# A change to a kernel

A Trainium2 kernel in raw Bass. Each change is traced through the code before it is run; then its result is given, and at the end why.

## The inputs

From the reference program:

~~~python
D_MODEL = 1024
BATCH = 1
SEQ = 512
DEPTH = 2
DEC_BATCH = 1
DEC_SEQ = 64
PAST_LEN = 128
CHUNK = 64
Q_BLOCK = 128
DSA_Q_BLOCK = 32
NORM_EPS = 1e-6
SUBLN_EPS = 1e-5
N_EVEN = (DEPTH + 1) // 2
N_ODD = DEPTH // 2
MLA_HEADS = 8
MLA_NOPE = 128
MLA_ROPE = 64
MLA_V = 128
Q_LORA = 384
KV_LORA = 256
ROPE_THETA = 10000.0
MLA_SCALE = (MLA_NOPE + MLA_ROPE) ** -0.5
DIFF_HEADS = 8
DIFF_DIM = 64
DIFF_SCALE = DIFF_DIM ** -0.5
DIFF_QK = DIFF_HEADS * 2 * DIFF_DIM
DSA_HEADS = 8
DSA_DIM = 128
DSA_W = DSA_HEADS * DSA_DIM
DSA_SCALE = DSA_DIM ** -0.5
IDX_HEADS = 8
IDX_DIM = 64
IDX_SCALE = IDX_DIM ** -0.5 * IDX_HEADS ** -0.5
DSA_TOPK = 256
NUM_BUCKETS = 32
MAX_DISTANCE = 128
REL_HEADS = 8
D_FF = -(-8 * D_MODEL // (3 * 256)) * 256
IN_EVEN = Q_LORA + KV_LORA + MLA_ROPE + 3 * DIFF_QK
SPLIT_EVEN = [Q_LORA, Q_LORA + KV_LORA, Q_LORA + KV_LORA + MLA_ROPE,
              Q_LORA + KV_LORA + MLA_ROPE + DIFF_QK, Q_LORA + KV_LORA + MLA_ROPE + 2 * DIFF_QK]
~~~

The reference program's inputs, by name, type and shape:

~~~text
x_prompt: float32 [1, 512, 1024]
x_sample: float32 [1, 64, 1024]
cache_mla_ckv: float32 [1, 1, 128, 256]
cache_mla_kpe: float32 [1, 1, 128, 64]
cache_diff_k: float32 [1, 1, 128, 8, 128]
cache_diff_v: float32 [1, 1, 128, 8, 128]
cache_dsa_k: float32 [1, 1, 128, 8, 128]
cache_dsa_v: float32 [1, 1, 128, 8, 128]
cache_dsa_kidx: float32 [1, 1, 128, 64]
g_attn_even: float32 [1, 1024]
w_in_even: float32 [1, 1024, 3776]
g_q_lora: float32 [1, 384]
w_q_up: float32 [1, 384, 1536]
g_kv_lora: float32 [1, 256]
w_kv_up: float32 [1, 256, 2048]
lambda_q1: float32 [1, 64]
lambda_k1: float32 [1, 64]
lambda_q2: float32 [1, 64]
lambda_k2: float32 [1, 64]
g_diff_subln: float32 [1, 128]
w_out_even: float32 [1, 2048, 1024]
g_attn_odd: float32 [1, 1024]
w_in_odd: float32 [1, 1024, 3656]
w_out_odd: float32 [1, 1024, 1024]
rel_bias_table: float32 [32, 8]
g_ffn: float32 [2, 1024]
w_gate: float32 [2, 1024, 2816]
w_up: float32 [2, 1024, 2816]
w_down: float32 [2, 2816, 1024]
g_final: float32 [1024]
~~~

## The kernel

This version passes the check below. Parts that the changes do not touch are left out, as marked.

~~~python
import math
from contextlib import ExitStack
import numpy as np
import concourse.bass as bass
from concourse import mybir
F32 = mybir.dt.float32
F32R = mybir.dt.float32r
BF16 = mybir.dt.bfloat16
ALU = mybir.AluOpType
ACT = mybir.ActivationFunctionType
P = 128
D = 1024
DT = D // P
SEQ, DEC, PAST = 512, 64, 128
CHUNK = 64
NT = SEQ + DEC
HALF = NT // 2
NK = NT + PAST
KHALF = NK // 2
QT = SEQ // P
TOK_TILES = QT + 1
NORM_EPS, SUBLN_EPS = 1e-6, 1e-5
HEADS = 8
HD = 128
Q_LORA, KV_LORA, ROPE = 384, 256, 64
QLT, KLT = Q_LORA // P, KV_LORA // P
# ... lines 27 to 30 left out
IDX_DIM = 64
# ... lines 32 to 38 left out
PARTS = (12, 10)
# ... lines 40 to 46 stand in the diff
REL = SEQ + P
# ... lines 48 to 54 left out
    def at(self, *name):
        return self.index[name]
    def made(self, *name):
        return self.index[name] + 1
def kind_of(h):
    return ("mla", "diff", "dsa")[h // HEADS]
LAYER_HEADS = (range(0, 16), range(16, 24))
ALL_HEADS = range(24)
# ... lines 63 to 77 left out
def build(nc, a, outs, scratch):
    units, acc, tr, sc, jobs = Order(), Order(), Order(), Order(), Order()
    unit_cols, unit_end = {}, {}
# ... lines 81 to 83 left out
        unit_cols[name] = cols
        unit_end[name] = end
# ... lines 86 to 111 left out
        for half in range(2):
# ... lines 113 to 172 left out
        for part, n in enumerate(PARTS):
# ... lines 174 to 233 left out
    unit_dmas = {n: 1 for n in units.names}
    unit_dmas[("kp",)] = 2
    unit_dmas[("ks",)] = 4
    for n in units.names:
        if n[0] == "pe":
# ... lines 239 to 248 stand in the diff
            turned.add(*n)
    def hidden_made(layer, part):
        return FT * layer + sum(PARTS[:part + 1])
    ctx = ExitStack()
    with ctx:
        base = (nc.sbuf_base + 63) // 64 * 64
        cursor = [base]
        def at(name, shape, dt, offset):
            return nc.alloc_sbuf_tensor_at(name, shape, dt, offset=offset)
        def size(shape, dt):
            n = int(np.prod(shape[1:])) * (2 if dt == BF16 else 4)
            return (n + 31) // 32 * 32
        def sb(name, shape, dt=F32):
            off = cursor[0]
            cursor[0] += size(shape, dt)
            return at(name, shape, dt, off)
        def overlay(start, *specs):
            out = []
            for name, shape, dt in specs:
                out.append(at(name, shape, dt, start))
                start += size(shape, dt)
# ... lines 270 to 278 stand in the diff
        IDN, ONES = sb("IDN", [P, P]), sb("ONES", [P, P])
        IDB = sb("IDB", [P, P], BF16)
        MROW, MONE = sb("MROW", [P, P], BF16), sb("MONE", [P, CHUNK], BF16)
        NG = 5 * DT + QLT + KLT + 1
        GV = sb("GV", [P, NG])
        GSUB = sb("GSUB", [P, 1])
# ... lines 285 to 292 stand in the diff
        PTh, PTl = sb("PTh", [P, QT, SEQ], F32R), sb("PTl", [P, QT, SEQ], F32R)
        PSh, PSl = sb("PSh", [P, 2, DEC], F32R), sb("PSl", [P, 2, DEC], F32R)
        PR0 = sb("PR0", [P, 2, SEQ])
# ... lines 296 to 305 left out
        YQ, YK, YV = sb("YQ", [P, NT]), sb("YK", [P, NK]), sb("YV", [P, NK])
# ... lines 307 to 310 left out
        VF, KF, KC = sb("VF", [P, TOK_TILES + 1, HD]), sb("KF", [P, TOK_TILES, HD]), sb("KC", [P, HD])
# ... lines 312 to 314 left out
        MH = (MH0, MH1)
        extras2 = max(end, end2)
        (QGh, QGl, CKh, CKl), end = overlay(
            extras2, ("QGh", [P, QLT, NT], F32R), ("QGl", [P, QLT, NT], F32R),
# ... lines 319 to 327 stand in the diff
        (GR, JREV, OH, VROW, TAB), e = overlay(
            extras2, ("GR", [NG, P], F32), ("JREV", [P, P], F32), ("OH", [BUCKETS, REL], F32), ("VROW", [HEADS, REL], F32),
            ("TAB", [BUCKETS, HEADS], F32))
        (LV,), e = overlay(e, ("LV", [P, 4, DIFF_DIM], F32))
        (YL, SQL, CKF, CCK), end5 = overlay(
# ... lines 333 to 339 stand in the diff
        (YX, YT), end7 = overlay(shared, ("YX", [P, DT, NT], F32), ("YT", [P, TOK_TILES, D], F32))
        assert max(end, end3, end6, end7) <= nc.sbuf_usable_end, (end, end3, end6, end7, nc.sbuf_usable_end)
        def pb(name, cols):
            return ctx.enter_context(nc.psum_tensor(name, [P, cols], F32))
        ACC = [pb("ACC0", 1024), pb("ACC1", 1024)]
        S = [pb("S0", 512), pb("S1", 512)]
# ... lines 346 to 352 stand in the diff
        s_done, s_free = sem("s_done"), sem("s_free")
        job_hi, job_lo = sem("job_hi"), sem("job_lo")
        x_in, c_in, r_in, cc_in = sem("x_in"), sem("c_in"), sem("r_in"), sem("cc_in")
        v_st, v_ld, bias_st = sem("v_st"), sem("v_ld"), [sem(f"bias_st{i}") for i in range(2)]
        bias_made = sem("bias_made")
        bias_in, kc_in, vc_in = [sem(f"bias_in{i}") for i in range(2)], sem("kc_in"), sem("vc_in")
        kf_out, vf_out, lat_out, kif_out, y_out = (sem(n) for n in ("kf_out", "vf_out", "lat_out", "kif_out", "y_out"))
        chain, achain, pchain = sem("dve_chain"), sem("act_chain"), sem("pool_chain")
        setup_c, setup_d = sem("setup_c"), sem("setup_d")
        xg_hi, xg_lo, sq_done, sacc = sem("xg_hi"), sem("xg_lo"), sem("sq_done"), sem("sacc")
        rt_done, rstd_done = sem("rt_done"), sem("rstd_done")
        lat_sq = sem("lat_sq")
        neg_max, exp_done, p_ready = sem("neg_max"), sem("exp_done"), sem("p_ready")
# ... lines 366 to 382 left out
        def last_s(h):
            return sc.made("s", h, TOK_TILES - 1, 1 if kind_of(h) == "diff" else 0)
# ... lines 385 to 392 left out
        def step_of(h, t):
            return h * TOK_TILES + t
        def maps(h):
            return 2 if kind_of(h) == "diff" else 1
# ... lines 397 to 402 stand in the diff
        block = ctx.enter_context(nc.Block())
        @block.sync
        def _(sp):
# ... lines 406 to 408 left out
            def unit_loads(name):
# ... lines 410 to 424 left out
                if w in ("q", "k", "v") and kind_of(g) != "mla":
                    src, first = (w_even, EVEN_LAT) if kind_of(g) == "diff" else (w_odd, 0)
# ... lines 427 to 430 left out
                    return [(0, 2 * P, tiles(a["w_kv_up"][0], 0, KLT, hh * 2 * HD, 2 * HD))]
# ... lines 432 to 461 stand in the diff
            gains = [a["g_attn_even"][0], a["g_ffn"][0], a["g_attn_odd"][0], a["g_ffn"][1], a["g_final"],
# ... lines 463 to 480 left out
            sp.dma_start(scratch["vrow"], VROW[:, :]).then_inc(v_st, 16)
            sp.wait_ge(v_st, 16)
            sp.dma_start(NSK[:, :, :], bass.AP(scratch["vrow"].tensor, 0, [[1, P], [REL, HEADS], [1, SEQ]])).then_inc(v_ld, 16)
            for h in range(HEADS):
                sp.wait_ge(bias_made, h + 1)
                sp.dma_start(scratch["bias"][h], STAGE[h % 2][:, :]).then_inc(bias_st[h % 2], 16)
# ... lines 487 to 489 left out
            sp.wait_ge(acc_free, acc.made("sum", 0))
# ... lines 491 to 522 stand in the diff
                        load_unit(w, g)
# ... lines 524 to 539 stand in the diff
                        what, k0 = c[0], c[1]
                        if kind_of(g) != "mla":
# ... lines 542 to 552 left out
            def ffn(layer):
                wg, wu, wd = a["w_gate"][layer], a["w_up"][layer], a["w_down"][layer]
                done = 0
                for part, n in enumerate(PARTS):
                    u0 = units.at("g", layer, part, 0)
                    vg = wg.rearrange("(k p) m -> p k m", p=P)
# ... lines 559 to 580 stand in the diff
                attention(h)
            for half in range(2):
# ... lines 583 to 588 left out
            for o in (0, IDX_DIM):
                sp.dma_start(KIC[:, o:o + IDX_DIM], a["cache_dsa_kidx"][0, 0]).then_inc(cc_in, 16)
# ... lines 591 to 599 left out
            sp.wait_ge(kif_out, 16 * 2)
            sp.wait_ge(y_out, 16 * TOK_TILES)
        FREE = 2
        def loop_down(eng, body, layer, part):
            peel = (layer, part) == (1, len(PARTS) - 1)
            with eng.Fori(0, DT // 2 - peel) as i:
                body(i)
            if peel:
                body(DT // 2 - 1, True)
        def used_halves(layer, part):
            return DT * (len(PARTS) * layer + part)
        def unit_begin(begin, g, chunk):
            what, k0 = chunk[0], chunk[1]
            if k0:
                return
            if kind_of(g) != "mla":
                begin(what, g)
            elif what in ("q", "pe"):
                begin(what, g)
            elif what == "k":
                begin("kv", g)
# ... lines 621 to 671 left out
        def job_room(name):
# ... lines 673 to 686 left out
            if w == "o":
# ... lines 688 to 702 stand in the diff
# ... lines 703 to 707 left out
# ... lines 708 to 714 stand in the diff
                    for b in range(2):
                        ins = pe.matmul(out[0:m, 512 * b:512 * b + width], left, right[:, b * width:(b + 1) * width],
                                        start=(first and part == 0), stop=(last and part == 2))
                return ins
# ... lines 719 to 729 left out
            def project_x(name, wname, k0, k1, norm, m=P, stride=P):
                out = open_pair(*name) if k0 == 0 else pair(acc.at(*name))
                wh, wl = unit_ready(*wname)
# ... lines 733 to 896 left out
            def burst(p):
                for m in range(DT):
                    out = open_pair("wo", p, m)
                    wh, wl = unit_ready("wo", p, m // 4)
# ... lines 901 to 905 left out
            def attention(h):
                g = None if last_of_layer(h) else h + 1
                for s in range(SLOTS):
# ... lines 909 to 918 left out
                    if g is not None and chunks(g)[s]:
                        what, k0, k1, _ = chunks(g)[s]
# ... lines 921 to 924 left out
            def ffn(layer):
# ... lines 926 to 928 left out
                for part, n in enumerate(PARTS):
                    u0, a0 = units.at("g", layer, part, 0), acc.at("g", layer, part, 0)
                    with pe.Fori(0, n // 2) as i:
                        for j in range(4):
# ... lines 933 to 939 stand in the diff
                    u0, a0, k_half = units.at("d", layer, part, 0, 0), acc.at("d", layer, part, 0), n // 2
                    pe.wait_ge(h_lo, FREE + hidden_made(layer, part))
                    with pe.Fori(0, DT // 2) as i:
                        for j in range(2):
                            out = pair(a0 + j)
                            pe.wait_ge(acc_free, a0 + j - 1 + 2 * i)
                            for half in range(2):
                                u = u0 + 2 * j + half
# ... lines 948 to 954 stand in the diff
# ... lines 955 to 960 left out
            def prologue(g):
                if kind_of(g) == "mla":
                    pe.wait_ge(job_lo, jobs.made("qg", QLT - 1))
# ... lines 964 to 966 left out
                    pe.wait_ge(job_lo, jobs.made("ckv", KLT - 1))
# ... lines 968 to 992 left out
            for t in IDX_TILES:
                for hh in range(HEADS):
# ... lines 995 to 1000 left out
                    for c0, c1, k0 in spans:
                        kc = slice(k0, k0 + c1 - c0)
# ... lines 1003 to 1009 left out
            for t in range(TOK_TILES):
                for c in range(2):
# ... lines 1012 to 1018 left out
# ... lines 1019 to 1034 stand in the diff
                src, hi, _ = job_of(name)
                act.wait_ge(*job_source(name))
                if name[0] == "v" and kind_of(name[1]) != "mla":
                    act.wait_ge(vc_in, 16 * (name[1] - 7))
# ... lines 1039 to 1041 left out
                act.activation(hi, src, ACT.Copy).then_inc(job_hi, 1)
# ... lines 1043 to 1047 left out
            def x_tile(m, norm, gcol, x_made):
                act.wait_ge(*x_made)
                if norm < 4:
                    act.activation(XGh[:, m, :], X[:, m, :], ACT.Copy, scale=GV[:, gcol + m:gcol + m + 1]).then_inc(xg_hi, 1)
# ... lines 1052 to 1054 left out
                act.activation(SQ[:, :], X[:, m, :], ACT.Square).then_inc(sq_done, 1)
# ... lines 1056 to 1062 stand in the diff
            begin("lat", 0)
# ... lines 1064 to 1091 left out
            def store_keys(g):
                act.wait_ge(t_free, tr.made("v5", g))
                dst = ("diff_k", "dsa_k")[kind_of(g) == "dsa"]
# ... lines 1095 to 1097 left out
                dst = ("diff_v", "dsa_v")[kind_of(g) == "dsa"]
                act.dma_start(outs[dst + "_prompt"][:, c].rearrange("(t p) d -> p t d", p=P), VF[:, 0:QT, :]).then_inc(vf_out, 16)
                act.dma_start(outs[dst + "_sample"][:, c], VF[0:DEC, QT, :]).then_inc(vf_out, 16)
            def exponents(h, t):
                kind, r, w = kind_of(h), rows_of(t), keys_of(t)
                scale = MLA_SCALE if kind == "mla" else DIFF_SCALE
                n = step_of(h, t)
                act.wait_ge(neg_max, n + 1)
                if n >= 2:
                    act.wait_ge(p_ready, n - 1)
                    act.wait_ge(t_done, tr.made("p", *divmod(n - 2, TOK_TILES)))
                if h == 0 and t == 0:
                    act.wait_ge(lat_out, 16 * 4)
                if h == 16 and t == 0:
                    act.wait_ge(kif_out, 16 * 2)
                for m in range(maps(h)):
                    act.activation(PR[m][0:r, n % 2, 0:w], SX[m][0:r, 0:w], ACT.Exp, bias=STAT[0:r, n % 2, 2 + m:3 + m],
                                   scale=scale, accum_out=STAT[0:r, n % 2, 4 + m:5 + m]).then_inc(exp_done, 1)
            def turned_hi(h, t):
# ... lines 1117 to 1123 left out
                else:
                    act.activation(PSh[0:DEC, 0, :], out[0:DEC, 0:DEC], ACT.Copy)
                    act.activation(PSh[:, 1, :], out[:, DEC:2 * DEC], ACT.Copy).then_inc(pt_hi, 1)
# ... lines 1127 to 1134 left out
            def attention(h):
# ... lines 1136 to 1147 stand in the diff
                            store_keys(h)
                    if 2 <= s < 2 + TOK_TILES:
# ... lines 1150 to 1155 stand in the diff
                        job("pe", g)
                    if s == 5 and burst_pair(h) is not None:
# ... lines 1158 to 1164 left out
            def tail(h, norm):
# ... lines 1166 to 1171 left out
                    job("o", h)
# ... lines 1173 to 1179 stand in the diff
                root(2 * layer + 1)
                for part, n in enumerate(PARTS):
                    u0, d0 = units.at("g", layer, part, 0), units.at("d", layer, part, 0, 0)
                    a0, da = acc.at("g", layer, part, 0), acc.at("d", layer, part, 0)
                    h0 = hidden_made(layer, part) - n
                    if part:
# ... lines 1186 to 1195 stand in the diff
                                act.activation(SG[:, q, :], G[:, q, :], ACT.Silu).then_inc(sg_done, 1)
                            else:
                                act.wait_ge(h_out, FREE + h0 + q + 1 + 2 * i)
                                act.activation(HHh[:, bass.ds(2 * i + q, 1), :], HF[:, q:q + 1, :], ACT.Copy).then_inc(h_hi, 1)
# ... lines 1200 to 1214 stand in the diff
                                act.wait_ge(acc_free, da + j // 2 + 1 + 2 * i)
# ... lines 1216 to 1264 left out
            for t in range(TOK_TILES):
                r = rows_of(t)
                act.wait_ge(t_free, tr.made("y", t, 1))
                dst = outs["y_prompt"][t * P:(t + 1) * P, :] if t < QT else outs["y_sample"]
                act.dma_start(dst, YT[0:r, t, :]).then_inc(y_out, 16)
        @block.vector
        def _(dve):
# ... lines 1272 to 1276 left out
            def unit_lo(name):
                if name is None:
                    return
# ... lines 1280 to 1287 stand in the diff
                dve.wait_ge(acc_done, acc.made(*name))
# ... lines 1289 to 1293 left out
            def x_lo(m, norm):
                gcol = GOFF[norm] + m
                dve.wait_ge(xg_hi, XFIN * norm + m + 1)
                dve.scalar_tensor_tensor(out=XGl[:, m, :], in0=X[:, m, :], scalar=GV[:, gcol:gcol + 1],
                                         in1=XGh[:, m, :].bitcast(F32), op0=ALU.mult, op1=ALU.subtract).then_inc(xg_lo, 1)
            def rstd(i):
                dve.wait_ge(acc_done, acc.made("sum", i))
                dve.tensor_scalar(two(RSTD[:, :]), halves(pair(acc.at("sum", i))), 1.0 / D, NORM_EPS,
                                  ALU.mult, ALU.add).then_inc(acc_free, 1)
# ... lines 1303 to 1310 left out
            for m in range(DT):
                dve.wait_ge(acc_done, acc.made("x", m))
                dve.tensor_copy(X[:, m, :], pair(acc.at("x", m))[:, 0:NT]).then_inc(acc_free, 1)
# ... lines 1314 to 1320 stand in the diff
            dve.wait_ge(r_in, 16 * 9)
# ... lines 1322 to 1325 left out
            for h in range(HEADS):
                st, out = STAGE[h % 2], pair(acc.at("bias", h))
                dve.wait_ge(acc_done, acc.made("bias", h))
                if h >= 2:
                    dve.wait_ge(bias_st[h % 2], 16 * (h // 2))
                dve.tensor_copy(st[:, 0:SEQ], out[:, 0:SEQ]).then_inc(acc_free, 1)
                dve.wait_ge(acc_free, acc.made("bias", h))
# ... lines 1333 to 1409 left out
                dve.tensor_tensor(Kl[:, NT:NK], T[tr.at("kc", g) % 2][:, 0:P], Kh[:, NT:NK].bitcast(F32),
                                  ALU.subtract).then_inc(t_free, 1)
# ... lines 1412 to 1478 left out
            def take_output(h):
                dve.wait_ge(acc_done, acc.made("pv", h))
                if h >= 2 and h % 16 not in (0, 1):
                    dve.wait_ge(job_lo, jobs.made("o", h - 2))
                dve.tensor_copy(BO[:, h % 2, :], pair(acc.at("pv", h))[:, 0:NT]).then_inc(acc_free, 1)
# ... lines 1484 to 1497 left out
            def attention(h):
# ... lines 1499 to 1512 stand in the diff
                            b_mean(h - 1)
                    if s == 3 and h % 16 and kind_of(h - 1) == "diff":
                        b_reciprocal(h - 1)
                    if 2 <= s < 2 + TOK_TILES:
                        turned_lo(h, s - 2)
# ... lines 1518 to 1523 stand in the diff
                        p = burst_pair(h)
                        if kind_of(p) == "diff":
# ... lines 1526 to 1545 left out
            def ffn(layer):
                norm = 2 * layer + 2
                rstd(2 * layer + 1)
                for part, n in enumerate(PARTS):
                    u0, d0 = units.at("g", layer, part, 0), units.at("d", layer, part, 0, 0)
                    a0, da = acc.at("g", layer, part, 0), acc.at("d", layer, part, 0)
# ... lines 1552 to 1560 stand in the diff
                                dve.wait_ge(sg_done, FREE + h0 + q - 1 + 2 * i)
                                dve.tensor_tensor(two(G[:, q, :]), halves(pair(a0 + j)), two(RSTD[:, :]), ALU.mult).then_inc(acc_free, 1)
                            else:
                                dve.wait_ge(h_out, FREE + h0 + q - 1 + 2 * i)
# ... lines 1565 to 1575 stand in the diff
                                m = q + 2 * i
# ... lines 1577 to 1579 left out
                                if part == 1 and norm < 4:
                                    dve.wait_ge(xg_hi, XFIN * norm + q + 1 + 2 * i)
                                    dve.scalar_tensor_tensor(
# ... lines 1583 to 1586 left out
                                        op0=ALU.mult, op1=ALU.subtract).then_inc(xg_lo, 1)
# ... lines 1588 to 1676 left out
        def _(pool):
# ... lines 1678 to 1682 left out
            def job(*name):
                src, hi, lo = job_of(name)
# ... lines 1685 to 1699 left out
# ... lines 1700 to 1706 stand in the diff
# ... lines 1707 to 1710 left out
            pool.wait_ge(t_free, tr.made("lat", QT))
# ... lines 1712 to 1717 stand in the diff
                job("pe", g)
            def attention(h):
                g = None if last_of_layer(h) else h + 1
                for s in range(SLOTS):
                    c = chunks(g)[s] if g is not None else None
                    if s == 0 and h % 16 and kind_of(h - 1) != "diff":
# ... lines 1724 to 1729 stand in the diff
                        rope(g)
                    if s == 5 and burst_pair(h) is not None and kind_of(burst_pair(h)) == "diff":
# ... lines 1732 to 1738 left out
            def ffn(layer):
                for part, n in enumerate(PARTS):
                    h0 = hidden_made(layer, part) - n
                    with pool.Fori(0, n // 2) as i:
                        for q in range(2):
# ... lines 1744 to 1748 left out
                            pool.tensor_tensor(HHl[:, bass.ds(2 * i + q, 1), :].rearrange("p a n -> p (a n)"), HF[:, q, :],
                                               HHh[:, bass.ds(2 * i + q, 1), :].rearrange("p a n -> p (a n)").bitcast(F32),
                                               ALU.subtract).then_inc(h_lo, 1)
# ... lines 1752 to 1760 left out
# ... lines 1761 to 1766 stand in the diff
# ... lines 1767 to 1775 left out
def _constants():
    f = np.float32
    pos = np.concatenate([np.arange(SEQ), PAST + np.arange(DEC)]).astype(f)
    half = ROPE // 2
# ... lines 1780 to 1791 left out
def kernel(**inputs):
# ... lines 1793 to 1801 left out
    for group, n in rows.items():
        for name, cols, _ in [("y", D, None)] + _TOKEN_OUTS:
            key = f"{name}_{group}"
            outs[key] = nc.dram_tensor(f"out_{key}_dram", (n, cols), F32, kind="ExternalOutput").ap()
    scratch = {"vrow": nc.dram_tensor("bias_row", (HEADS, REL), F32, kind="Internal").ap(),
               "bias": nc.dram_tensor("bias_tiles", (HEADS, P, BIAS_W), F32, kind="Internal").ap()}
# ... lines 1808 to 1811 left out
        for name, _, shape in _TOKEN_OUTS:
            result.append(got[f"out_{name}_{group}_dram"].reshape(1, 1, n, *shape))
    return tuple(result)
~~~

## The check

Each version is built for the chip and then run in the instruction-level simulator with its race detector on. The run must end, and the outputs must be finite and agree with the reference within bounds. A version can fail by a data race, a semaphore race, a deadlock, NaN or inf, wrong values, a read of memory that it has not written, or a refusal by the build. The simulator fills memory that was never written with NaN and refuses most reads of bytes that still belong to an earlier tile.

## Change 1, to the kernel above

~~~diff
--- before.py
+++ after.py
@@ -40,7 +40,8 @@
 EVEN_LAT = Q_LORA + KV_LORA + ROPE
 ODD_IDX = 3 * HEADS * HD
 UNIT = 8 * P
-RAW_SLOTS, SPLIT_SLOTS = 4, 2
+SLOTS_ATTENTION, SLOTS_FFN = 3, 4
+AHEAD = 2
 BIG = -1.0e30
 TAKEN = -3.0e38
 BIAS_W = SEQ + DEC + PAST
@@ -239,10 +240,15 @@
             unit_dmas[n] = 3 * QLT
         if n[0] == "kv":
             unit_dmas[n] = 1
-    raw_value, run = {}, [0] * RAW_SLOTS
-    for i, n in enumerate(units.names):
-        run[i % RAW_SLOTS] += 16 * unit_dmas[n]
-        raw_value[n] = run[i % RAW_SLOTS]
+    slot_of, before_in_slot, raw_value = {}, {}, {}
+    held, run = [None] * SLOTS_FFN, [0] * SLOTS_FFN
+    for n in units.names:
+        free = range(SLOTS_FFN if n[0] in "gud" else SLOTS_ATTENTION)
+        slot = min(free, key=lambda x: -1 if held[x] is None else units.at(*held[x]))
+        slot_of[n], before_in_slot[n] = slot, held[slot]
+        held[slot] = n
+        run[slot] += 16 * unit_dmas[n]
+        raw_value[n] = run[slot]
     turned = Order()
     for n in tr.names:
         if n[0] in ("p", "kc", "cc", "kic"):
@@ -270,9 +276,14 @@
             return out, start
         X = sb("X", [P, DT, NT])
         XGh, XGl = sb("XGh", [P, DT, NT], F32R), sb("XGl", [P, DT, NT], F32R)
-        RAW = [sb(f"RAW{i}", [P, UNIT]) for i in range(RAW_SLOTS)]
-        WH = [sb(f"WH{i}", [P, UNIT], F32R) for i in range(SPLIT_SLOTS)]
-        WL = [sb(f"WL{i}", [P, UNIT], F32R) for i in range(SPLIT_SLOTS)]
+        RAW = [sb(f"RAW{i}", [P, UNIT]) for i in range(SLOTS_ATTENTION)]
+        WH = [sb(f"WH{i}", [P, UNIT], F32R) for i in range(SLOTS_ATTENTION)]
+        WL = [sb(f"WL{i}", [P, UNIT], F32R) for i in range(SLOTS_ATTENTION)]
+        own = nc.sbuf_usable_end // 32 * 32 - 3 * size([P, UNIT], F32)
+        (raw, wh, wl), e = overlay(own, ("RAW3", [P, UNIT], F32), ("WH3", [P, UNIT], F32R), ("WL3", [P, UNIT], F32R))
+        RAW.append(raw)
+        WH.append(wh)
+        WL.append(wl)
         RSTD = sb("RSTD", [P, NT])
         sq_off = cursor[0]
         SQ, SACC = sb("SQ", [P, NT]), sb("SACC", [P, NT])
@@ -285,8 +296,7 @@
         LAM = sb("LAM", [P, 4])
         NLAM = sb("NLAM", [P, 1])
         STAT = sb("STAT", [P, 2, 16])
-        WIDX = sb("WIDX", [P, TOK_TILES, HEADS])
-        TOP8 = sb("TOP8", [P, 8])
+        SEED = sb("SEED", [P, 1])
         shared = cursor[0]
         RSTDQ = sb("RSTDQ", [P, NT])
         arena = cursor[0]
@@ -319,9 +329,11 @@
             ("CKh", [P, KLT, NK], F32R), ("CKl", [P, KLT, NK], F32R))
         (QPh, QPl), e = overlay(sq_off, ("QPh", [P, NT], F32R), ("QPl", [P, NT], F32R))
         (RB,), e = overlay(extras2, ("RB", [P, 2, NT], F32))
-        (QIh, QIl, KIh, KIl, SEL), end3 = overlay(
-            extras2, ("QIh", [P, 4, NT], F32R), ("QIl", [P, 4, NT], F32R),
-            ("KIh", [P, NK], F32R), ("KIl", [P, NK], F32R), ("SEL", [P, 3 * P + 2 * P + 4 * P + 192], BF16))
+        (SEL, WIDX, TOP8), end3 = overlay(
+            extras2, ("SEL", [P, 3 * P + 2 * P + 4 * P + 192], BF16), ("WIDX", [P, TOK_TILES, HEADS], F32),
+            ("TOP8", [P, 8], F32))
+        assert end3 <= own
+        (QIh, QIl), end3 = overlay(end3, ("QIh", [P, 4, NT], F32R), ("QIl", [P, 4, NT], F32R))
         (SCO,), e = overlay(sq_off, ("SCO", [P, 2, SEQ], F32))
         (XT, NSK), end4 = overlay(arena, ("XT", [P, TOK_TILES, D], F32), ("NSK", [P, HEADS, SEQ], F32))
         assert end4 <= second
@@ -333,7 +345,10 @@
             arena, ("YL", [P, QLT + KLT, NT], F32), ("SQL", [P, QLT + KLT, NT], F32),
             ("CKF", [P, TOK_TILES, KV_LORA + ROPE], F32), ("CCK", [P, KV_LORA + P], F32))
         assert end5 <= second
-        (KIF, KIC), e = overlay(arena, ("KIF", [P, TOK_TILES, IDX_DIM + HEADS], F32), ("KIC", [P, P], F32))
+        (KIF, KIC, KIh, KIl), e = overlay(
+            arena, ("KIF", [P, TOK_TILES, IDX_DIM + HEADS], F32), ("KIC", [P, P], F32),
+            ("KIh", [P, NK], F32R), ("KIl", [P, NK], F32R))
+        assert e <= arena + 2 * size([P, QT, SEQ], F32)
         (HHh, HHl, G, SG, U, HF), end6 = overlay(
             shared, ("HHh", [P, PARTS[0], NT], F32R), ("HHl", [P, PARTS[0], NT], F32R),
             ("G", [P, 2, NT], F32), ("SG", [P, 2, NT], F32), ("U", [P, 2, NT], F32), ("HF", [P, 2, NT], F32))
@@ -346,7 +361,7 @@
         T = [pb("T0", 512), pb("T1", 512)]
         def sem(name):
             return ctx.enter_context(nc.semaphore(name))
-        raw_in = [sem(f"raw_in{i}") for i in range(RAW_SLOTS)]
+        raw_in = [sem(f"raw_in{i}") for i in range(SLOTS_FFN)]
         w_hi, w_lo, w_used = sem("w_hi"), sem("w_lo"), sem("w_used")
         acc_done, acc_free = sem("acc_done"), sem("acc_free")
         t_done, t_free = sem("t_done"), sem("t_free")
@@ -397,6 +412,8 @@
         def sel_cols(t):
             start = {1: 0, 2: 2 * P, 3: 5 * P, 4: 9 * P}[t]
             return start, keys_of(t)
+        def slot_at(u):
+            return slot_of[units.names[u]]
         GOFF = {0: 0, 1: DT, 2: 2 * DT, 3: 3 * DT, 4: 4 * DT}
         GQ, GKV, GS = 5 * DT, 5 * DT + QLT, 5 * DT + QLT + KLT
         XFIN = DT
@@ -432,30 +449,30 @@
                 if w == "wo":
                     src = a["w_out_even"][0] if g < 16 else a["w_out_odd"][0]
                     return [(0, 4 * P, tiles(src, (g % 16) * P, 2, name[2] * 4 * P, 4 * P))]
-            def raw_view(i, name, off, n):
-                v = RAW[i % RAW_SLOTS][:, 0:unit_cols[name]]
+            def raw_view(name, off, n):
+                v = RAW[slot_of[name]][:, 0:unit_cols[name]]
                 per = {"kv": KLT, "wo": 2}.get(name[0], unit_cols[name] // P)
                 if name[0] == "ki":
                     per = DT
                 return v.rearrange("p (k m) -> p k m", k=per)[:, :, off:off + n]
             def load_unit(*name):
-                i = units.at(*name)
-                if i >= RAW_SLOTS:
-                    sp.wait_ge(w_lo, i - RAW_SLOTS + 1)
+                raw, loaded = RAW[slot_of[name]], raw_in[slot_of[name]]
+                if before_in_slot[name]:
+                    sp.wait_ge(w_lo, units.made(*before_in_slot[name]))
                 if name[0] == "pe":
                     wq = a["w_q_up"][0]
                     half = ROPE // 2
                     for k in range(QLT):
                         rows = wq[k * P:(k + 1) * P, :].rearrange("p (h c) -> p h c", c=HD + ROPE)
                         pe = rows[:, name[1]:name[1] + 2, HD:HD + ROPE]
-                        dst = RAW[i % RAW_SLOTS][:, k * P:(k + 1) * P].rearrange("p (h c) -> p h c", h=2)
-                        dsw = RAW[i % RAW_SLOTS][:, (QLT + k) * P:(QLT + k + 1) * P].rearrange("p (h c) -> p h c", h=2)
-                        sp.dma_start(dst, pe).then_inc(raw_in[i % RAW_SLOTS], 16)
-                        sp.dma_start(dsw[:, :, 0:half], pe[:, :, half:ROPE]).then_inc(raw_in[i % RAW_SLOTS], 16)
-                        sp.dma_start(dsw[:, :, half:ROPE], pe[:, :, 0:half]).then_inc(raw_in[i % RAW_SLOTS], 16)
+                        dst = raw[:, k * P:(k + 1) * P].rearrange("p (h c) -> p h c", h=2)
+                        dsw = raw[:, (QLT + k) * P:(QLT + k + 1) * P].rearrange("p (h c) -> p h c", h=2)
+                        sp.dma_start(dst, pe).then_inc(loaded, 16)
+                        sp.dma_start(dsw[:, :, 0:half], pe[:, :, half:ROPE]).then_inc(loaded, 16)
+                        sp.dma_start(dsw[:, :, half:ROPE], pe[:, :, 0:half]).then_inc(loaded, 16)
                     return
                 for off, n, src in unit_loads(name):
-                    sp.dma_start(raw_view(i, name, off, n), src).then_inc(raw_in[i % RAW_SLOTS], 16)
+                    sp.dma_start(raw_view(name, off, n), src).then_inc(loaded, 16)
             sp.dma_start(XT[:, 0:QT, :], a["x_prompt"][0].rearrange("(t p) d -> p t d", p=P)).then_inc(x_in, 16)
             sp.dma_start(XT[0:DEC, QT, :], a["x_sample"][0]).then_inc(x_in, 16)
             sp.dma_start(IDN[:, :], a["eye"]).then_inc(c_in, 16)
@@ -491,32 +508,6 @@
             sp.dma_start(CCK[:, 0:KV_LORA], a["cache_mla_ckv"][0, 0]).then_inc(cc_in, 16)
             for o in (0, ROPE):
                 sp.dma_start(CCK[:, KV_LORA + o:KV_LORA + o + ROPE], a["cache_mla_kpe"][0, 0]).then_inc(cc_in, 16)
-            def load_bias(h):
-                if h == 8:
-                    sp.wait_ge(s_done, last_s(7))
-                    for stored in bias_st:
-                        sp.wait_ge(stored, 16 * HEADS // 2)
-                elif h == 9:
-                    pass
-                elif h == 16 or h == 17:
-                    sp.wait_ge(s_free, last_s(15))
-                else:
-                    sp.wait_ge(s_free, last_s(h - 2))
-                sp.dma_start(MH[h % 2][:, :], scratch["bias"][h % HEADS]).then_inc(bias_in[h % 2], 16)
-            def load_cache(g):
-                if kind_of(g) == "mla":
-                    return
-                k_src, v_src = (a["cache_diff_k"], a["cache_diff_v"]) if kind_of(g) == "diff" else (a["cache_dsa_k"], a["cache_dsa_v"])
-                if g > 8:
-                    sp.wait_ge(t_done, tr.made("kc", g - 1))
-                sp.dma_start(KC[:, :], k_src[0, 0, :, g % HEADS, :]).then_inc(kc_in, 16)
-            def load_values(g):
-                if kind_of(g) == "mla":
-                    return
-                _, v_src = (None, a["cache_diff_v"]) if kind_of(g) == "diff" else (None, a["cache_dsa_v"])
-                if g >= 8:
-                    sp.wait_ge(job_lo, jobs.made("v", g - 1))
-                sp.dma_start(VF[:, TOK_TILES, :], v_src[0, 0, :, g % HEADS, :]).then_inc(vc_in, 16)
             def prologue(g):
                 if kind_of(g) == "mla":
                     for w in ("pe", "q", "kv"):
@@ -524,16 +515,8 @@
                 else:
                     for w in "qkv":
                         load_unit(w, g)
-                    load_cache(g)
             def attention(h):
                 g = None if last_of_layer(h) else h + 1
-                if kind_of(h) != "mla":
-                    load_bias(h) if h in (8, 16) else None
-                    if g is not None:
-                        load_bias(g)
-                    load_values(h)
-                if g is not None:
-                    load_cache(g)
                 for s in range(SLOTS):
                     c = chunks(g)[s] if g is not None else None
                     if c:
@@ -559,22 +542,22 @@
                     vu = wu.rearrange("(k p) m -> p k m", p=P)
                     with sp.Fori(0, n // 2) as i:
                         for j in range(4):
-                            sp.wait_ge(w_lo, u0 + j + 1 - RAW_SLOTS + 4 * i)
+                            sp.wait_ge(w_lo, u0 + j + 1 - SLOTS_FFN + 4 * i)
                             sp.dma_start(
-                                RAW[(u0 + j) % RAW_SLOTS][:, :].rearrange("p (k m) -> p k m", k=DT),
+                                RAW[slot_at(u0 + j)][:, :].rearrange("p (k m) -> p k m", k=DT),
                                 (vg, vu)[j % 2][:, :, bass.ds(2 * P * i + (done + j // 2) * P, P)],
-                            ).then_inc(raw_in[(u0 + j) % RAW_SLOTS], 16)
+                            ).then_inc(raw_in[slot_at(u0 + j)], 16)
                     u0 = units.at("d", layer, part, 0, 0)
                     with sp.Fori(0, DT // 2) as i:
                         for j in range(4):
                             k = n // 2
                             r0 = (done + (j % 2) * k) * P
                             vd = wd[r0:r0 + k * P, :].rearrange("(k p) m -> p k m", p=P)
-                            sp.wait_ge(w_lo, u0 + j + 1 - RAW_SLOTS + 4 * i)
+                            sp.wait_ge(w_lo, u0 + j + 1 - SLOTS_FFN + 4 * i)
                             sp.dma_start(
-                                RAW[(u0 + j) % RAW_SLOTS][:, 0:k * P].rearrange("p (k m) -> p k m", k=k),
+                                RAW[slot_at(u0 + j)][:, 0:k * P].rearrange("p (k m) -> p k m", k=k),
                                 vd[:, :, bass.ds(2 * P * i + (j // 2) * P, P)],
-                            ).then_inc(raw_in[(u0 + j) % RAW_SLOTS], 16)
+                            ).then_inc(raw_in[slot_at(u0 + j)], 16)
                     done += n
             prologue(0)
             for h in LAYER_HEADS[0]:
@@ -688,15 +671,14 @@
                 before = g - g % 2 - 2
                 return (acc_done, acc.made("wo", before, DT - 1)) if before >= 0 else None
         def split_unit_room(name):
-            i = units.at(*name)
-            if i < SPLIT_SLOTS:
+            old = before_in_slot[name]
+            if old is None:
                 return None
-            old = units.names[i - SPLIT_SLOTS]
             if unit_end[old] is None:
-                return w_used, sum(1 for n in units.names[:i - SPLIT_SLOTS + 1] if unit_end[n] is None)
+                return w_used, sum(1 for n in units.names[:units.made(*old)] if unit_end[n] is None)
             return acc_done, acc.made(*unit_end[old])
         def next_unit(*name):
-            i = units.at(*name) + 1
+            i = units.at(*name) + AHEAD
             return units.names[i] if i < len(units.names) else None
         @block.tensor
         def _(pe):
@@ -708,7 +690,7 @@
             def unit_ready(*name):
                 i = units.at(*name)
                 pe.wait_ge(w_lo, i + 1)
-                return WH[i % SPLIT_SLOTS], WL[i % SPLIT_SLOTS]
+                return WH[slot_of[name]], WL[slot_of[name]]
             def k_tile(out, wh, wl, col, m, xh, xl, first, last, width=HALF):
                 lh, ll = wh[:, col:col + m], wl[:, col:col + m]
                 for part, (left, right) in enumerate(((lh, xh), (lh, xl), (ll, xh))):
@@ -933,7 +915,7 @@
                             out = pair(a0 + j)
                             pe.wait_ge(w_lo, u0 + j + 1 + 4 * i)
                             pe.wait_ge(acc_free, a0 + j - 1 + 4 * i)
-                            wh, wl = WH[(u0 + j) % 2], WL[(u0 + j) % 2]
+                            wh, wl = WH[slot_at(u0 + j)], WL[slot_at(u0 + j)]
                             for k in range(DT):
                                 ins = k_tile(out, wh, wl, k * P, P, XGh[:, k, :], XGl[:, k, :], k == 0, k == DT - 1)
                             ins.then_inc(acc_done, 1)
@@ -948,7 +930,7 @@
                                 pe.wait_ge(w_lo, u + 1 + 4 * i)
                                 for k in range(k_half):
                                     kk = half * k_half + k
-                                    ins = k_tile(out, WH[u % 2], WL[u % 2], k * P, P, HHh[:, kk, :], HHl[:, kk, :],
+                                    ins = k_tile(out, WH[slot_at(u)], WL[slot_at(u)], k * P, P, HHh[:, kk, :], HHl[:, kk, :],
                                                  kk == 0, kk == n - 1)
                                 ins.then_inc((w_used, acc_done)[half], 1)
             def run_layer_attention(layer):
@@ -1019,16 +1001,16 @@
                     ins.then_inc(t_done, 1)
         @block.scalar
         def _(act):
-            def unit_hi(name, cols=None):
+            def unit_hi(name):
                 if name is None:
                     return
-                i = units.at(*name)
-                n = cols or unit_cols[name]
-                act.wait_ge(raw_in[i % RAW_SLOTS], raw_value[name])
+                n = unit_cols[name]
+                slot = slot_of[name]
+                act.wait_ge(raw_in[slot], raw_value[name])
                 room = split_unit_room(name)
                 if room:
                     act.wait_ge(*room)
-                act.activation(WH[i % SPLIT_SLOTS][:, 0:n], RAW[i % RAW_SLOTS][:, 0:n], ACT.Copy).then_inc(w_hi, 1)
+                act.activation(WH[slot][:, 0:n], RAW[slot][:, 0:n], ACT.Copy).then_inc(w_hi, 1)
             def begin(*name):
                 unit_hi(next_unit(*name))
             def job(*name):
@@ -1056,7 +1038,8 @@
             def root(i):
                 act.wait_ge(acc_free, acc.made("sum", i))
                 act.activation(RSTD[:, :], RSTD[:, :], ACT.Sqrt).then_inc(rt_done, 1)
-            unit_hi(units.names[0])
+            for name in units.names[:AHEAD]:
+                unit_hi(name)
             act.wait_ge(acc_free, acc.made("gv"))
             for m in range(DT):
                 x_tile(m, 0, GOFF[0], (acc_free, acc.made("x", m)))
@@ -1136,12 +1119,10 @@
                 g = None if last_of_layer(h) else h + 1
                 for s in range(SLOTS):
                     c = chunks(g)[s] if g is not None else None
-                    if c:
-                        unit_begin(begin, g, c)
+                    if s < TOK_TILES:
+                        exponents(h, s)
                     if s == 0 and h % 16:
                         b_square(h - 1) if kind_of(h - 1) == "diff" else job("o", h - 1)
-                    if s < TOK_TILES:
-                        exponents(h, s)
                     if s == 2:
                         job("v", h)
                         if kind_of(h) != "mla":
@@ -1150,6 +1131,8 @@
                         turned_hi(h, s - 2)
                     if s == 7 and g is not None and kind_of(g) != "mla":
                         cached_keys_hi(g)
+                    if c:
+                        unit_begin(begin, g, c)
                     if c and c[2] == c[3] and c[0] in ("q", "k"):
                         job(c[0], g)
                     if c and c[0] == "ps":
@@ -1173,7 +1156,7 @@
                 begin("wo", h - 1, 0)
                 for m in range(DT):
                     if m == 4:
-                        unit_hi(next_unit("wo", h - 1, 1))
+                        begin("wo", h - 1, 1)
                     x_tile(m, norm, GOFF[norm], (acc_free, acc.made("wo", h - 1, m)))
             def ffn(layer):
                 norm = 2 * layer + 2
@@ -1186,10 +1169,11 @@
                         act.wait_ge(acc_done, acc.made("d", layer, 0, DT - 1))
                     with act.Fori(0, n // 2) as i:
                         for j in range(4):
-                            u = u0 + j + 1
-                            act.wait_ge(raw_in[u % RAW_SLOTS], raw_value[units.names[u]] + 16 * i)
+                            u = u0 + j + AHEAD
+                            slot = slot_at(u)
+                            act.wait_ge(raw_in[slot], raw_value[units.names[u]] + 16 * i)
                             act.wait_ge(acc_done, a0 + j + 4 * i)
-                            act.activation(WH[u % 2][:, :], RAW[u % RAW_SLOTS][:, :], ACT.Copy).then_inc(w_hi, 1)
+                            act.activation(WH[slot][:, :], RAW[slot][:, :], ACT.Copy).then_inc(w_hi, 1)
                             q = j // 2
                             if j % 2 == 0:
                                 act.wait_ge(acc_free, a0 + j + 1 + 4 * i)
@@ -1200,15 +1184,16 @@
                     w0 = used_halves(layer, part)
                     def down(i, is_last=False):
                         for j in range(4):
-                            u = d0 + j + 1
-                            if not (is_last and j == 3):
-                                act.wait_ge(raw_in[u % RAW_SLOTS], raw_value[units.names[u]] + 16 * i)
+                            u = d0 + j + AHEAD
+                            if not (is_last and j >= 2):
+                                slot = slot_at(u)
+                                act.wait_ge(raw_in[slot], raw_value[units.names[u]] + 16 * i)
                                 if j % 2 == 0:
                                     act.wait_ge(acc_done, da + j // 2 + 2 * i)
                                 else:
                                     act.wait_ge(w_used, w0 + j // 2 + 1 + 2 * i)
-                                c = UNIT if j == 3 else n // 2 * P
-                                act.activation(WH[u % 2][:, 0:c], RAW[u % RAW_SLOTS][:, 0:c], ACT.Copy).then_inc(w_hi, 1)
+                                c = UNIT if j >= 2 else n // 2 * P
+                                act.activation(WH[slot][:, 0:c], RAW[slot][:, 0:c], ACT.Copy).then_inc(w_hi, 1)
                             if part == 1 and j % 2:
                                 m = j // 2 + 2 * i
                                 tile = X[:, bass.ds(m, 1), :].rearrange("p a n -> p (a n)")
@@ -1280,8 +1265,9 @@
                 i = units.at(*name)
                 n = unit_cols[name]
                 dve.wait_ge(w_hi, i + 1)
-                dve.tensor_tensor(WL[i % SPLIT_SLOTS][:, 0:n], RAW[i % RAW_SLOTS][:, 0:n],
-                                  WH[i % SPLIT_SLOTS][:, 0:n].bitcast(F32), ALU.subtract).then_inc(w_lo, 1)
+                slot = slot_of[name]
+                dve.tensor_tensor(WL[slot][:, 0:n], RAW[slot][:, 0:n], WH[slot][:, 0:n].bitcast(F32),
+                                  ALU.subtract).then_inc(w_lo, 1)
             def begin(*name):
                 unit_lo(next_unit(*name))
             def evacuate(name, write):
@@ -1314,7 +1300,8 @@
                 if m:
                     x_lo(m - 1, 0)
             x_lo(DT - 1, 0)
-            unit_lo(units.names[0])
+            for name in units.names[:AHEAD]:
+                unit_lo(name)
             begin("lat", 0)
             dve.wait_ge(acc_done, acc.made("vrow"))
             dve.tensor_scalar(VROW[:, :], pair(acc.at("vrow"))[0:HEADS, 0:REL], 1.0 / DIFF_SCALE, None, ALU.mult).then_inc(acc_free, 1)
@@ -1499,14 +1486,12 @@
                 g = None if last_of_layer(h) else h + 1
                 for s in range(SLOTS):
                     c = chunks(g)[s] if g is not None else None
-                    if c:
-                        unit_begin(begin, g, c)
-                    if s == 0 and h % 16:
-                        take_output(h - 1)
                     if 1 <= s < 1 + TOK_TILES:
                         normalise(h, s - 1)
                     if s < TOK_TILES:
                         row_maxima(h, s)
+                    if s == 0 and h % 16:
+                        take_output(h - 1)
                     if s == 1:
                         take_values(h)
                         if h % 16 and kind_of(h - 1) == "diff":
@@ -1518,6 +1503,8 @@
                     if s == 7 and g is not None and kind_of(g) != "mla":
                         cached_keys_lo(g)
                         take_keys(g)
+                    if c:
+                        unit_begin(begin, g, c)
                     if c and c[2] == c[3]:
                         write_projection(g, c[0])
                     if s == 5 and burst_pair(h) is not None:
@@ -1552,9 +1539,10 @@
                     h0 = hidden_made(layer, part) - n
                     with dve.Fori(0, n // 2) as i:
                         for j in range(4):
-                            u, q = u0 + j + 1, j // 2
+                            u, q = u0 + j + AHEAD, j // 2
+                            slot = slot_at(u)
                             dve.wait_ge(w_hi, u + 1 + 4 * i)
-                            dve.tensor_tensor(WL[u % 2][:, :], RAW[u % RAW_SLOTS][:, :], WH[u % 2][:, :].bitcast(F32),
+                            dve.tensor_tensor(WL[slot][:, :], RAW[slot][:, :], WH[slot][:, :].bitcast(F32),
                                               ALU.subtract).then_inc(w_lo, 1)
                             dve.wait_ge(acc_done, a0 + j + 1 + 4 * i)
                             if j % 2 == 0:
@@ -1565,11 +1553,12 @@
                                 dve.tensor_tensor(two(U[:, q, :]), halves(pair(a0 + j)), two(RSTD[:, :]), ALU.mult).then_inc(acc_free, 1)
                     def down(i, is_last=False):
                         for j in range(4):
-                            u = d0 + j + 1
-                            if not (is_last and j == 3):
-                                c = UNIT if j == 3 else n // 2 * P
+                            u = d0 + j + AHEAD
+                            if not (is_last and j >= 2):
+                                slot = slot_at(u)
+                                c = UNIT if j >= 2 else n // 2 * P
                                 dve.wait_ge(w_hi, u + 1 + 4 * i)
-                                dve.tensor_tensor(WL[u % 2][:, 0:c], RAW[u % RAW_SLOTS][:, 0:c], WH[u % 2][:, 0:c].bitcast(F32),
+                                dve.tensor_tensor(WL[slot][:, 0:c], RAW[slot][:, 0:c], WH[slot][:, 0:c].bitcast(F32),
                                                   ALU.subtract).then_inc(w_lo, 1)
                             if j % 2:
                                 q = j // 2
@@ -1700,7 +1689,7 @@
             pool.memset(STAT[:, :, :], 0.0).then_inc(setup_c, 1)
             pool.memset(VF[:, :, :], 0.0).then_inc(setup_c, 1)
             for s in (sg_done, h_out, h_lo):
-                pool.memset(TOP8[:, :], 0.0).then_inc(s, FREE)
+                pool.memset(SEED[:, :], 0.0).then_inc(s, FREE)
                 pool.wait_ge(s, FREE)
             add_squares(0)
             for i in range(QLT):
@@ -1712,6 +1701,23 @@
             for name, c0, c1 in (("mla_ckv", 0, KV_LORA), ("mla_kpe", KV_LORA, KV_LORA + ROPE)):
                 pool.dma_start(outs[name + "_prompt"].rearrange("(t p) d -> p t d", p=P), CKF[:, 0:QT, c0:c1]).then_inc(lat_out, 16)
                 pool.dma_start(outs[name + "_sample"], CKF[0:DEC, QT, c0:c1]).then_inc(lat_out, 16)
+            def load_bias(h):
+                if h in (8, 9):
+                    pool.wait_ge(s_done, last_s(7))
+                    for stored in bias_st:
+                        pool.wait_ge(stored, 16 * HEADS // 2)
+                else:
+                    pool.wait_ge(s_free, last_s(h - 2))
+                pool.dma_start(MH[h % 2][:, :], scratch["bias"][h % HEADS]).then_inc(bias_in[h % 2], 16)
+            def load_cached_keys(g):
+                if g > 8:
+                    pool.wait_ge(t_done, tr.made("kc", g - 1))
+                src = a["cache_diff_k"] if kind_of(g) == "diff" else a["cache_dsa_k"]
+                pool.dma_start(KC[:, :], src[0, 0, :, g % HEADS, :]).then_inc(kc_in, 16)
+            def load_cached_values(g):
+                pool.wait_ge(job_lo, jobs.made("v", g - 1))
+                src = a["cache_diff_v"] if kind_of(g) == "diff" else a["cache_dsa_v"]
+                pool.dma_start(VF[:, TOK_TILES, :], src[0, 0, :, g % HEADS, :]).then_inc(vc_in, 16)
             def rope(g):
                 pool.wait_ge(acc_free, acc.made("ps", g))
                 pool.tensor_tensor(YQ[:, :], YQ[:, :], YK[:, 0:NT], ALU.add).then_inc(rope_sum, 1)
@@ -1724,6 +1730,16 @@
                         job("o", h - 1)
                     if s == 2:
                         job("v", h)
+                        if g is not None and kind_of(g) != "mla":
+                            load_cached_keys(g)
+                    if s == 6:
+                        if g is not None and kind_of(g) != "mla":
+                            load_cached_values(g)
+                        if h == 7:
+                            load_bias(8)
+                            load_bias(9)
+                        if kind_of(h) != "mla" and h + 2 < len(ALL_HEADS):
+                            load_bias(h + 2)
                     if c and c[2] == c[3] and c[0] in ("q", "k"):
                         job(c[0], g)
                     if c and c[0] == "ps":
@@ -1761,6 +1777,8 @@
             ffn(0)
             for i in range(4):
                 job("qi", i)
+            load_cached_keys(16)
+            load_cached_values(16)
             job("q", 16)
             job("k", 16)
             for h in LAYER_HEADS[1]:
~~~

### Trace

**Step 1. The hunks, in order.**
- Constants: `RAW_SLOTS, SPLIT_SLOTS = 4, 2` become `SLOTS_ATTENTION, SLOTS_FFN = 3, 4` and `AHEAD = 2`.
- Slot table: `slot_of`, `before_in_slot` and `raw_value` are computed by oldest holder; only names with `n[0] in "gud"` may take slot 3.
- SBUF: three RAW/WH/WL sets, and a fourth at `own`, the top of SBUF. `SEED` is new; `WIDX` and `TOP8` move to `extras2`; `KIh`/`KIl` move into the arena; `QIh`/`QIl` follow `end3`.
- `raw_in` and `slot_at(u)`.
- SP: `load_unit` uses the table. The bias and cache loads leave SP. The FFN loads index by `slot_at`.
- `split_unit_room` and `next_unit` (+2).
- PE: WH/WL by slot.
- ACT: `unit_hi`, two initial units, reordered attention, FFN copies two ahead.
- DVE: the same for WL.
- Pool: memsets `SEED`; issues the bias, key and value loads.

**Step 2. Space and the fourth slot.** A unit buffer is 1024 × 4 = 4096 bytes per partition, so `own` lies 12288 bytes below the usable end. `QIh` and `QIl` are 4 × 576 × 4 = 9216 bytes each, and they may reach into it, since `assert end3 <= own` stands before they are laid out. Could QI meet slot 3 in use? Slot 3 serves only FFN units. QI is written after the layer 1 projections, which the PE issues after the FFN(0) matmuls that read WH3 and WL3. The Trainium skill's TensorE page states that matmuls start and complete in program order. The next DMA into RAW3 belongs to FFN(1), behind `sp.wait_ge(w_lo, u0 + j + 1 - SLOTS_FFN + 4 * i)`, and in SP's program order after all of its layer 1 attention loads. That overlap closes.

**Step 3. KIh/KIl in the arena.** KIF is 5 × 72 × 4 = 1440 bytes, KIC 512, and KIh and KIl 2816 each: 7584 bytes, under the assert's two PT tiles of 8192 each. HHh covers those bytes in FFN(0), and its last readers are down matmuls, ahead of the index projections on the PE. PTh is written from transposes that the PE makes in the attention of head 16. Where the index matmuls are called relative to that attention is on left-out lines, so that order is not judged.

**Step 4. The table through FFN(0).** On entry slot 3 holds `None`, whose key is -1, so the first `g` unit takes slot 3. The next three take slots 0 to 2 in order of age; call these a, b, c. From then on the oldest holder is always four units back, and the slots repeat 3, a, b, c. Part 0 has 2 × 12 = 24 gate/up units and 16 down units; part 1 has 20 and 16. All are multiples of four, so the part 1 base `d0 = units.at("d", 0, 1, 0, 0)` also takes slot 3. Its last four are d0+12 in 3, d0+13 in a, d0+14 in b, d0+15 in c.

**Step 5. Gate/up loop.** ACT copies `u = u0 + j + AHEAD` after `act.wait_ge(acc_done, a0 + j + 4 * i)`. The old holder is u0+j-2, whose matmul is done at `a0 + j - 1`; the wait is one stricter. The unit it additionally demands, u0+j-1, was split earlier, so no circle arises. For a middle trip i=3, j=2 in part 0, u stands for u0+16, slot 3, and `raw_value[u0+4] + 48` counts three further 16-increments in slot 3: u0+8, u0+12, u0+16. Correct. The last trip, i=5, j=2, names u0+24, the first down unit, still in slot 3. That closes too, because the cycle continues into `d`.

**Step 6. Down loop, first and middle trips.** For j=0, u = d0+2 (slot b); j=1 gives d0+3 (c); j=2 gives d0+4 (3); j=3 gives d0+5 (a). At i=2, j=2 stands for d0+12: `raw_value[d0+4] + 32` on `raw_in[3]`, exactly reached by the load of d0+12. The room waits, `da + j // 2 + 2 * i` and `w0 + j // 2 + 1 + 2 * i`, refer to units already split.

**Step 7. Down loop, last trip, part 0.** i=3, j=2 and 3 stand for d0+16 and d0+17, which are part 1's first gate and up units. They are in "gud", so they do take slots 3 and a. This handover holds.

**Step 8. Down loop, last trip, layer 0 part 1.** What are d0+16 and d0+17 here? No FFN part follows in this layer, so they are the first layer 1 units, loaded by SP after `ffn(0)`. Their exact names are on left-out lines, but only `g`, `u`, `d` units may use slot 3. For others `free = range(SLOTS_ATTENTION)`, so d0+16 takes the oldest of slots 0 to 2, which is a (held by d0+13), and d0+17 takes b.

The loop does not know that. It evaluates `slot = slot_at(u)` at trace time with u = d0+4, hence slot 3 for every trip. Is this trip peeled? `peel = (layer, part) == (1, len(PARTS) - 1)` is true only for layer 1 part 1; for layer 0 part 1 all four trips run in `eng.Fori(0, DT // 2 - peel)` with `is_last` false.

So at i=3, j=2 ACT executes `act.wait_ge(raw_in[3], raw_value[d0+4] + 48)`. Slot 3 has received d0, d0+4, d0+8 and d0+12, ending at `raw_value[d0+4] + 32`. The wait needs 16 more.

**Step 9. Who could supply the 16?** The next unit in slot 3 is the first gate unit of FFN(1), loaded by SP only after all layer 1 attention units. SP can load d0+16 (waits for d0+13's split), d0+17 and d0+18 (d0+14's and d0+15's). The fourth, d0+19, goes into slot a and waits in `load_unit` for `units.made` of d0+16. That `w_lo` count needs DVE, whose `dve.wait_ge(w_hi, u + 1 + 4 * i)` needs ACT's copy of d0+16. ACT stands at the `raw_in[3]` wait. SP waits on DVE, DVE on ACT, ACT on SP: a closed circle. The queues are in order, so no later ACT instruction can step around it.

**Step 10. Could the old scheme hide this?** Before, `u % RAW_SLOTS` and `u % SPLIT_SLOTS` gave every unit its slot whatever its kind, so the same loop ran over the layer boundary correctly. The irregular table breaks that assumption at this one boundary. Had the wait passed, DVE would also have paired the wrong RAW and WH tiles there, but that is never reached.

**Step 11. Remaining places, briefly.** The removed `load_bias` waits on `s_done`, `bias_st` and `s_free` reappear on Pool; the bias loads for 16 and 17 now wait `last_s(14)` and `last_s(15)`, matching their MH parity. `load_cached_values(g)` waits for job `v` of g-1, issued at s == 2 before the load at s == 6. For 16, `tr.made("kc", 15)` and job `v` 15 precede in layer 0. `SEED` is written by the memset that names it. No earlier stop appears in the printed lines.

**Step 12. Forecast.** The circular wait at the end of FFN(0)'s second down loop holds on every schedule and precedes all compute in layer 1. The overlaps of QI and KI come later and look ordered where printed. The version should stop in a deadlock.

Verdict before the run: it deadlocks (chance of passing: 4 in 100).

### Result

The version deadlocked.

~~~text
DeadlockException: Deadlock detected!
simulate(): machine quiescent with 14 timeline(s) still parked — deadlock:
  Core 0: ACT waits for SP, SP waits for DVE, DVE waits for ACT.
  The program has branches, so an instruction said to be still to come may never run.
  Core 0: ACT is stuck at I-11568 (EventSemaphore, just before kernel.py:1196): raw_in3 (Sem103) is 304 and must be >= 320. SP I-606 (DMACopy, kernel.py:546) would add 16, but comes 40 instructions after I-520, where SP is stuck; 3 more instructions would add to it.
  Core 0: SP is stuck at I-520 (DMACopy, kernel.py:475): w_lo (Sem105) is 143 and must be >= 144. DVE I-14831 (TensorTensor, kernel.py:1561) adds 1 on each pass of its loop, and DVE is stuck in that loop at I-14865; 58 more instructions would add to it.
  Core 0: DVE is stuck at I-14865 (TensorTensor, kernel.py:1561): w_hi (Sem104) is 143 and must be >= 144. ACT I-11537 (Activation, kernel.py:1196) adds 1 on each pass of its loop, and ACT is stuck in that loop at I-11568; 58 more instructions would add to it.
  Core 0: PE is stuck at I-6431 (Matmult, kernel.py:703): sacc (Sem141) is 23 and must be >= 24. PL I-16737 (TensorTensor, kernel.py:1684) would add 1, but comes 1 instruction after I-16736, where PL is stuck; 16 more instructions would add to it.
  Core 0: PL is stuck at I-16736 (EventSemaphore, ju
~~~

## Trying a fix

Steps 8 and 9 found it. ACT needs 320 on `raw_in3`, while the 19 slot-3 loads of FFN(0) give 304; SP and DVE close the circle at `w_lo` and `w_hi` 144. A repair must take the last trip's real unit from the table, in ACT and in DVE's twin.

~~~diff
--- before.py
+++ after.py
@@ -585,9 +585,9 @@
         FREE = 2
         def loop_down(eng, body, layer, part):
-            peel = (layer, part) == (1, len(PARTS) - 1)
+            peel = part == len(PARTS) - 1
             with eng.Fori(0, DT // 2 - peel) as i:
                 body(i)
             if peel:
-                body(DT // 2 - 1, True)
+                body(DT // 2 - 1, layer == 1)
         def used_halves(layer, part):
             return DT * (len(PARTS) * layer + part)
@@ -1184,9 +1184,10 @@
                     w0 = used_halves(layer, part)
                     def down(i, is_last=False):
+                        first, trip = (d0 + 4 * i, 0) if isinstance(i, int) else (d0, i)
                         for j in range(4):
-                            u = d0 + j + AHEAD
+                            u = first + j + AHEAD
                             if not (is_last and j >= 2):
                                 slot = slot_at(u)
-                                act.wait_ge(raw_in[slot], raw_value[units.names[u]] + 16 * i)
+                                act.wait_ge(raw_in[slot], raw_value[units.names[u]] + 16 * trip)
                                 if j % 2 == 0:
                                     act.wait_ge(acc_done, da + j // 2 + 2 * i)
@@ -1553,10 +1554,11 @@
                                 dve.tensor_tensor(two(U[:, q, :]), halves(pair(a0 + j)), two(RSTD[:, :]), ALU.mult).then_inc(acc_free, 1)
                     def down(i, is_last=False):
+                        first, trip = (d0 + 4 * i, 0) if isinstance(i, int) else (d0, i)
                         for j in range(4):
-                            u = d0 + j + AHEAD
+                            u = first + j + AHEAD
                             if not (is_last and j >= 2):
                                 slot = slot_at(u)
                                 c = UNIT if j >= 2 else n // 2 * P
-                                dve.wait_ge(w_hi, u + 1 + 4 * i)
+                                dve.wait_ge(w_hi, u + 1 + 4 * trip)
                                 dve.tensor_tensor(WL[slot][:, 0:c], RAW[slot][:, 0:c], WH[slot][:, 0:c].bitcast(F32),
                                                   ALU.subtract).then_inc(w_lo, 1)
~~~

The peeled trip reads slot and load count from the table, so d0+16 and d0+17 use slots a and b. Their rooms still fit: `acc_done` da+7 frees d0+13, `w_used` w0+8 frees d0+14. Layer 1 still skips both units. The risks are an integer `i` reaching left-out lines of the two bodies, and a hidden fault in layer 1, where the moved index tiles first run. A pass is likelier than not. Chance of passing: 77 in 100.

The patched version passed the check.

The patched version passed, so the simulator finds the circle gone and no second fault in layer 1, where the forecast feared one; it was not run on a chip. The patch cures the fault: ACT and DVE now look up the unit that the last trip stands for. It adds no wait and gives up no part of the change; the trip moves out of the runtime loop. The printed gate/up loops need no such mending.

## Why change 1 failed

The rule comes from code and message: waits form a circle that nothing outside feeds. A slot that is read when a loop is traced holds for every trip only while the rotation repeats, and the table breaks it where units outside "gud" follow. The modulo by a fixed slot count protected these lines before. `peel` covered only layer 1, where no unit follows the last down loop.

A chip would likely hang too: the waits are in the program, and the Trainium skill's hang-debugging page names unsatisfiable semaphore waits as a cause (not run).

The trace in hindsight. The forecast before the run was right. Steps 8 and 9 decided it, and both hold. Step 3 left the order of the index matmuls open, and step 8 the names of the layer 1 units, both on left-out lines. The failing run confirms the circle. The pass of the patched version answers the arena and QI doubts for the simulator, as those lines are not in the repair.

To carry over. When a fixed rotation of slots becomes a table that depends on the kind of unit, check every runtime loop that takes a slot from the table: the slot read at trace time must be right on every trip, and at each boundary also on a last trip that looks ahead past the loop's own units, not only on the one already peeled.
